# A change to a kernel

A Trainium2 kernel in raw Bass. Each change is traced through the code before it is run; then its result is given, and at the end why.

## The inputs

From the reference program:

~~~python
D_MODEL = 2048
BATCH = 1
SEQ = 512
DEPTH = 2
HEAD_DIM = 128
ROPE_DIM = HEAD_DIM // 4
ROPE_THETA = 500000.0
Q_BLOCK = 128
NSA_HEADS = 6
NSA_KV_HEADS = 2
NSA_GROUP = NSA_HEADS // NSA_KV_HEADS
CMP_LEN = 32
CMP_STRIDE = 16
SLC_LEN = 64
SLC_TOPK = 16
WINDOW = 512
FORCE_BONUS = 1.0e4
GDN_HEADS = 6
GDN_CONV = 4
GDN_CHUNK = 64
SB_HEADS = 4
NSA_W = NSA_HEADS * HEAD_DIM
KV_W = NSA_KV_HEADS * HEAD_DIM
GDN_W = GDN_HEADS * HEAD_DIM
SB_W = SB_HEADS * HEAD_DIM
MIX_W = NSA_W + GDN_W + SB_W
IN_SPLITS = (NSA_W, KV_W, KV_W, KV_W, KV_W, KV_W, KV_W, 3 * NSA_HEADS, NSA_W,
             3 * GDN_W, GDN_HEADS, GDN_HEADS, GDN_W,
             SB_W, SB_W, SB_W, SB_W)
IN_COLS = sum(IN_SPLITS)
DEEPNORM_ALPHA = (2 * DEPTH) ** 0.25
DEEPNORM_BETA = (8 * DEPTH) ** -0.25
LN_EPS = 1e-5
RMS_EPS = 1e-6
NEG_INF = -1e30
kernel_name = 'hybrid_nsa_gdn_stickbreak_trunk'
~~~

The reference program's inputs, by name, type and shape:

~~~text
x: float32 [1, 512, 2048]
c: float32 [1, 2048]
positions: int32 [1, 512]
w_mod: float32 [2, 2048, 6144]
b_mod: float32 [2, 6144]
w_in: float32 [2, 2048, 8222]
w_out: float32 [2, 2048, 2048]
ln_g: float32 [2, 2048]
ln_b: float32 [2, 2048]
cmp_pe_k: float32 [2, 32, 128]
cmp_pe_v: float32 [2, 32, 128]
cmp_w1_k: float32 [2, 4096, 128]
cmp_w2_k: float32 [2, 128, 128]
cmp_w1_v: float32 [2, 4096, 128]
cmp_w2_v: float32 [2, 128, 128]
gdn_conv_w: float32 [2, 4, 2304]
gdn_a_log: float32 [2, 6]
gdn_dt_bias: float32 [2, 6]
gdn_norm_g: float32 [2, 128]
~~~

## The kernel

This version passes the check below. Parts that the changes do not touch are left out, as marked.

~~~python
from contextlib import ExitStack
import numpy as np
import concourse.bass as bass
from concourse import mybir
F32 = mybir.dt.float32
F32R = mybir.dt.float32r
I32 = mybir.dt.int32
ALU = mybir.AluOpType
ACT = mybir.ActivationFunctionType
AX = mybir.AxisListType.X
P = 128
# ... lines 12 to 18 stand in the diff
N_CMP = (SEQ - CMP_LEN) // CMP_STRIDE + 1
SCALE = HD ** -0.5
ALPHA = (2 * DEPTH) ** 0.25
# ... lines 22 to 29 left out
KT = DM // P
TT = SEQ // P
# ... lines 32 to 34 left out
MIX_T = (NSA_W + GDN_W + SB_W) // P
SMALL_HALVES = 4
def mixed(tiles, m_each, m_first=0):
    items, m = [], m_first
    for i, t in enumerate(tiles):
        for half in range(2):
# ... lines 41 to 59 left out
LEVELS = (2, 4, 8, 16, 32)
def layout(has_next):
    group = len(group_items(has_next))
    at, n = {"group": SMALL_HALVES, "group_len": group}, SMALL_HALVES + KVH * group
# ... lines 64 to 84 left out
    SMALL_AT[_name] = (SMALL_W, _w)
    SMALL_W += _w
# ... lines 87 to 108 stand in the diff
    blocks["cmp_mul"] = seen.reshape(P, -1)
    rot = np.zeros((P, 2 * ROPE_HALF))
# ... lines 111 to 119 left out
    at, where = 0, {}
# ... lines 121 to 123 left out
    return np.concatenate([np.asarray(b, np.float32) for b in blocks.values()], 1), where
def build(nc, x, positions, c, b_mod, mod0, small_cols, stream, small, lns, const, out, where, layers=DEPTH):
    x_norm = nc.dram_tensor("x_norm", (TT, P, DM), F32, kind="Internal").ap()
    ctx = ExitStack()
    with ctx:
        def sb(name, shape, dt=F32):
            return ctx.enter_context(nc.sbuf_tensor(name, shape, dt))
        h_hi = sb("h_hi", [P, KT, SEQ], F32R)
        h_lo = sb("h_lo", [P, KT, SEQ], F32R)
        yT = sb("yT", [P, MIX_T, SEQ])
        ring = sb("ring", [P, NS, HALF])
        w_hi = sb("w_hi", [P, 2, HALF], F32R)
        w_lo = sb("w_lo", [P, 2, HALF], F32R)
        acc = sb("acc", [P, DM])
        cst = sb("cst", [P, const.shape[1]])
        rope_cs = sb("rope_cs", [2 * ROPE_HALF, 2, SEQ])
# ... lines 140 to 145 stand in the diff
        modT = sb("modT", [P, 2, KT])
        ident_r = sb("ident_r", [P, P], F32R)
        causal_r = sb("causal_r", [P, P], F32R)
        h_mod = sb("h_mod", [P, 2, KT])
# ... lines 150 to 155 left out
        tiny = sb("tiny", [P, 40])
# ... lines 157 to 161 left out
        def C(name, parts=P):
            at, n = where[name]
            return cst[0:parts, at:at + n]
# ... lines 165 to 169 left out
        taps, gnorm = small_part("taps"), small_part("norm_g")
        ident, ones = C("ident"), C("ones")
# ... lines 172 to 177 left out
        bank = [ctx.enter_context(nc.psum_tensor(f"bank{i}", [P, SEQ], F32)) for i in range(8)]
        PJ, SB_, TB, OB, MB = bank[0:2], bank[2:4], bank[4:6], bank[6], bank[7]
        XT = [bank[4], bank[5], bank[2], bank[3]]
        ODD = [bank[0], bank[1], bank[6], bank[7]]
        def A(i, parts=P):
            return arena[0:parts, i, :]
        def tiles(ap):
# ... lines 185 to 196 stand in the diff
        qT, szq, z_raw, z_tanh = [A(8), A(9)], [A(10), A(11)], A(12), A(13)
        v_raw = [A(14), A(15)]
# ... lines 199 to 202 left out
        semaphores = {}
        def S(name):
# ... lines 205 to 212 stand in the diff
                   "o_used": 8, "rec_vn": 1, "rec_state": 1, "gdn_lv_y": 1, "lb_ready": 1,
                   "sb_exp": 1, "sb_pv": 1}
# ... lines 215 to 218 left out
        def after(name, n):
            return n + CREDITS.get(name, 0)
# ... lines 221 to 223 left out
            S(name)
        block = ctx.enter_context(nc.Block())
# ... lines 226 to 234 stand in the diff
        sb_2_fill = spread(2 * KT, [1] * SB_STEPS)
        sb_3_fill = spread(KT, [1, 1, 1] + [0] * (SB_STEPS - 3))
# ... lines 237 to 260 left out
        def _(sp):
# ... lines 262 to 270 left out
            for l in range(layers):
# ... lines 272 to 278 left out
                def load(first, n):
                    with sp.Fori(0, n // NS) as n4:
                        for i in range(NS):
                            sp.wait_ge(S(f"raw_free{i}"), n4 + ((HALVES_AT[l] + first) // NS + 1))
# ... lines 283 to 287 left out
                if l < layers - 1:
                    sp.wait_ge(S("y_ready"), after("y_ready", l * 16 + NSA_H + GDN_H))
# ... lines 290 to 299 left out
        def _(pe):
            mm, tr = pe.matmul, pe.transpose
            def each_tile(dst, lhs, rhs):
                for t in range(TT):
# ... lines 304 to 313 stand in the diff
                    at = slice(t * P, (t + 1) * P)
                    last = tr(dst[:, at], src[:, at], ident)
                return last
            def column_tile(tile, split, b, k0, k1):
                for k in range(k0, k1):
                    half, i = divmod(k, KT // 2)
                    if k == 0:
                        pe.wait_ge(S("p_copied"), tile)
                    if i == 0 or k == k0:
                        pe.wait_ge(S("split_ready"), split + half + 1)
# ... lines 324 to 342 left out
            for l in range(layers):
# ... lines 344 to 371 left out
                for t in range(TT):
                    last = mm(MB[:, t * 32:t * 32 + N_SMALL], A(16, N_SMALL)[:, t * P:(t + 1) * P],
                              ident[0:N_SMALL, 0:N_SMALL], start=True, stop=True)
                last.then_inc(S("smallT_done"), 1)
# ... lines 376 to 382 stand in the diff
                        column_tile(l * LAYER_TILES + g * GROUP_TILES + tile,
                                    split_of_group(l, g) + 2 * tile, tile % 2, k0, k1)
# ... lines 385 to 430 left out
                    for r in range(GROUP):
                        H = G * GROUP + r
                        q = qT[r % 2]
                        for s in range(NSA_STEPS):
# ... lines 435 to 463 left out
                            if s == 2:
                                pe.wait_ge(S("cmp_pT_ready"), H + 1)
                                pe.wait_ge(S("y_ready"), after("y_ready", l * 16 + g * GROUP + r))
# ... lines 467 to 484 left out
                                last.then_inc(S("pv_done"), 1)
                    if l < DEPTH - 1:
# ... lines 487 to 504 stand in the diff
                    for s in range(GDN_STEPS):
# ... lines 506 to 512 stand in the diff
                            transposes(TB[0], A(0)).then_inc(S("gdn_kT"), 1)
                        if s == 1:
# ... lines 515 to 520 stand in the diff
                            transposes(MB, A(17)).then_inc(S("gdn_iT"), 1)
# ... lines 522 to 581 stand in the diff
                        if fill is sb_3_fill:
                            for i, k0, k1 in parts(fill, s):
# ... lines 584 to 586 left out
                        if s == 0:
                            pe.wait_ge(S("y_ready"), after("y_ready", l * 16 + NSA_H + GDN_H + h))
                            pe.wait_ge(S("p_copied"), after("p_copied", tile_of_lot(l, GDN_H + h) + 3))
                            transposes(MB, raw[:, 2, TAPS - 1:]).then_inc(S("sb_vT"), 1)
# ... lines 591 to 655 left out
        def _(act):
            def fn(*args, **kw):
                made = act.activation(*args, **kw)
                act.drain()
                return made
# ... lines 661 to 666 left out
            def copy_ended(l, h, fill, s):
                for i in ended(fill, s):
                    copy_lot(l, h + (1 if i < LOT - 1 else 2), (i + 1) % LOT)
# ... lines 670 to 680 left out
            for l in range(layers):
                for k in range(KT):
                    if k % 2 == 0 or k == 1:
                        act.wait_ge(S("h_even"), l * (KT // 2) + k // 2 + 1)
                    if k % 2:
# ... lines 686 to 688 left out
                        fn(A(16 + k % 4), XT[k % 4][:, :], ACT.Identity, scale=h_mod[:, 0, k:k + 1],
                           bias=h_mod[:, 1, k:k + 1]).then_inc(S("h_odd"), 1)
# ... lines 691 to 714 left out
                with act.Fori(0, KVH) as g:
# ... lines 716 to 747 left out
                    for r in range(GROUP):
                        H = G * GROUP + r
                        for s in range(NSA_STEPS):
# ... lines 751 to 759 left out
                            if s == 0:
                                act.wait_ge(S("cmp_scored2"), H + 1)
                                fn(cmp_s, cmp_s, ACT.Exp).then_inc(S("cmp_exp"), 1)
                            if 1 <= s <= 8:
# ... lines 764 to 766 left out
                                fn(prob[u % 2][:, 0:w], SB_[(u + 1) % 2][:, 0:w], ACT.Exp, scale=SCALE,
                                   bias=tiny[:, u:u + 1], accum_out=tiny[:, 8 + u:9 + u]).then_inc(S("exp_done"), 1)
                            if 2 <= s <= 9:
# ... lines 770 to 773 left out
                                fn(probT[u % 2][:, 0:w], TB[(u + 1) % 2][:, 0:w], ACT.Copy)\
                                    .then_inc(S("pt_ready"), 1)
# ... lines 776 to 859 stand in the diff
                    for s in range(SB_STEPS):
                        if not last:
                            copy_ended(l, h + GDN_H, fill, s)
                        elif ended(fill, s):
                            copy_lot(l, N_LOTS - 1, LOT - 1)
                        if s == 0:
                            act.wait_ge(S("y_ready"), after("y_ready", l * 16 + NSA_H + GDN_H + h))
                        if s == (3 if last else 0):
                            fn(A(4), raw[:, 3, TAPS - 1:], ACT.Tanh, scale=0.5).then_inc(S("sb_ztanh"), 1)
                        if s < TT:
# ... lines 870 to 874 left out
                            fn(e, e, ACT.Ln, bias=1.0).then_inc(S("sb_ln"), 1)
                        if 1 <= s <= TT:
# ... lines 877 to 879 left out
                            fn(A(16 - s % 2)[:, 0:w], A(13 + (s - 1) % 2)[:, 0:w], ACT.Exp).then_inc(S("sb_exp"), 1)
                        if last and s >= 3:
                            for k in range((s - 3) * 5, (s - 2) * 5):
                                fn(h_hi[:, k, :], yT[:, k, :], ACT.Copy).then_inc(S("y_hi"), 1)
# ... lines 884 to 906 left out
                fn(tiny[:, 20:24], tiny[:, 16:20], ACT.Exp, scale=-0.5).then_inc(S("rstd_ready"), 1)
                act.wait_ge(S("nmr_ready"), l + 1)
                for t in range(2 if l < layers - 1 else 1):
                    fn(xres[:, t, :], xres[:, t, :], ACT.Identity, scale=tiny[:, 20 + t:21 + t],
                       bias=tiny[:, 36 + t:37 + t]).then_inc(S("norm_act"), 1)
# ... lines 912 to 918 left out
        @block.gpsimd
        def _(pool):
# ... lines 921 to 927 stand in the diff
            pool.wait_ge(S("const_in"), 48)
            two_pi = 2 * np.pi
            c1 = 6.28125
            c2 = float(np.float32(two_pi - c1))
# ... lines 932 to 934 left out
            def ts(*args):
                pool.tensor_scalar(*args)
                pool.drain()
            pool.tensor_copy(n, pos.bitcast(I32))
            pool.drain()
            ts(angle, n, C("misc", 32)[:, 0:1], None, M)
            for i, phase in enumerate((np.pi / 2, 0.0)):
# ... lines 942 to 945 left out
                for step, c_ in enumerate((c1, c2, c3)):
                    ts(part, n, -c_, None, M)
                    pool.tensor_tensor(r, part, angle if step == 0 else r, Ad)
                    pool.drain()
# ... lines 950 to 992 left out
        def _(dve):
            def drained(op):
                def run(*args, **kw):
                    made = op(*args, **kw)
# ... lines 997 to 999 left out
            tt, ts, stt, cp, reduce, reciprocal, bn_stats, bn_aggr, fill = map(drained, (
                dve.tensor_tensor, dve.tensor_scalar, dve.scalar_tensor_tensor, dve.tensor_copy,
                dve.tensor_reduce, dve.reciprocal, dve.bn_stats, dve.bn_aggr, dve.memset))
            M, Ad, Su, Mx = ALU.mult, ALU.add, ALU.subtract, ALU.max
# ... lines 1004 to 1036 left out
            for l in range(layers):
# ... lines 1038 to 1081 left out
                with dve.Fori(0, KVH) as g:
# ... lines 1083 to 1107 left out
                    first = CMP_LEN - 1
# ... lines 1109 to 1116 left out
                    for r in range(GROUP):
# ... lines 1118 to 1155 left out
                        stt(yT[:, bass.ds(g * GROUP + r, 1), :].rearrange("p a n -> p (a n)"), OB[:, :], 0.5,
                            szq[r % 2], M, M).then_inc(S("y_ready"), 1)
# ... lines 1158 to 1163 left out
                per_token = lambda i: over(coef_h[:, i, :].unsqueeze(2), BIG)
                conv_heads = taps.rearrange("p (k h) -> p k h", h=GDN_H)
                def conv(h, src, dst, part, first, end):
                    if first == 0:
                        dve.wait_ge(S("p_copied"), after("p_copied", tile_of_lot(l, h) + src + 1))
                    for k in range(first, end):
                        tap, x_ = conv_h[:, k, part:part + 1], raw[:, src, k:k + SEQ]
                        if k == 0:
                            ts(A(dst), x_, tap, None, M)
                        else:
                            stt(A(dst), x_, tap, A(dst), M, Ad)
                    if end == TAPS:
                        sync().then_inc(S("gdn_conv"), 1)
# ... lines 1177 to 1251 stand in the diff
                            tt(tiles(A(9)), tiles(TB[0][:, :]), per_token(5), M)
# ... lines 1253 to 1289 stand in the diff
                def stick(h, kind, items, first_k, more=0):
                    last = kind == "sb_3"
                    B = l * SB_H + h
                    for i in range(2):
                        dve.wait_ge(S("p_copied"), after("p_copied", tile_of_lot(l, GDN_H + h) + i + 1))
                        ts(A(i), raw[:, i, TAPS - 1:], (1.0, SCALE)[i], None, M).then_inc(S(f"raw_used{i}"), 1)
                    sync().then_inc(S("sb_qk"), 1)
                    dve.wait_ge(S("sb_vT"), B + 1)
                    cp(A(2), MB[:, :]).then_inc(S("sb_v"), 1)
                    dve.sem_inc(S("raw_used2"), 1)
                    def silu_of_z():
                        dve.wait_ge(S("sb_ztanh"), B + 1)
                        stt(A(3), A(4), 1.0, raw[:, 3, TAPS - 1:], Ad, M).then_inc(S("raw_used3"), 1)
# ... lines 1303 to 1386 left out
def weight_stream(w_mod, w_in, w1_k, w1_v, w_out):
# ... lines 1388 to 1394 left out
    def part(l, first, items, k_first=0):
        for item in items:
            loads.append(lot_tile(l, first + item[1])[item[2]] if item[0] == "C"
                         else mod_half(l, 2, item[1] + 2 * k_first))
    for l in range(DEPTH):
        for g in range(KVH):
            tiles = [halves(columns(w_in, start, g)[l]) for start in (C_KC, C_VC, C_KS, C_VS, C_KW, C_VW)]
# ... lines 1402 to 1423 left out
def small_weights(w2_k, w2_v, conv_w, norm_g, pe_k, pe_v, dt_bias, a_log, ln_g, ln_b):
    taps = conv_w.reshape(DEPTH, TAPS * 18, P).swapaxes(1, 2)
    rows = [np.broadcast_to(v[:, None, :], (DEPTH, P, GDN_H)) for v in (dt_bias, a_log)]
    before = [np.roll(v, 1, 0).reshape(DEPTH, KT, P).swapaxes(1, 2) for v in (ln_g, ln_b)]
# ... lines 1428 to 1432 left out
def kernel(x, c, positions, w_mod, b_mod, w_in, w_out, ln_g, ln_b, cmp_pe_k, cmp_pe_v, cmp_w1_k,
# ... lines 1434 to 1449 left out
    args = [nc.dram_tensor(n, a.shape, mybir.dt.from_np(a.dtype), kind="ExternalInput").ap()
# ... lines 1451 to 1455 left out
~~~

## The check

Each version is built for the chip and then run in the instruction-level simulator with its race detector on. The run must end, and the outputs must be finite and agree with the reference within bounds. A version can fail by a data race, a semaphore race, a deadlock, NaN or inf, wrong values, a read of memory that it has not written, or a refusal by the build. The simulator fills memory that was never written with NaN and refuses most reads of bytes that still belong to an earlier tile. The race detector takes semaphore waits and drains, with what follows from them, as order. Queue order serves between TensorE's matmuls and transposes, except in the row-tile case below; on another engine it does not order a compute instruction's write after an earlier compute instruction's read, whatever the distance. It also counts as data races, when nothing orders them, two engines on one PSUM bank and 32-partition quadrant, reads included; two matmuls from different row tiles of one tiling mode into one bank and quadrant; and two Pool instructions in which different Q7 cores both read or both write the same 16 partitions, the cores being counted from each operand's start partition. A wait on an engine's compute instruction covers its earlier compute instructions. Most reads of SBUF or PSUM bytes last written under another tensor's name are refused, padding included.

## Change 1, to the kernel above

~~~diff
--- before.py
+++ after.py
@@ -12,7 +12,7 @@
 DEPTH, SEQ, DM, HD = 2, 512, 2048, 128
 ROPE_HALF, ROPE_THETA = 16, 500000.0
 KVH, GROUP, CMP_LEN, CMP_STRIDE = 2, 3, 32, 16
-GDN_H, TAPS, CHUNK = 6, 4, 64
+GDN_H, TAPS, CHUNK, HALF_C = 6, 4, 128, 64
 SB_H = 4
 NSA_H = KVH * GROUP
 NSA_W, KV_W, GDN_W, SB_W = 6 * HD, 2 * HD, 6 * HD, 4 * HD
@@ -87,22 +87,20 @@
 def constants():
     r = np.arange(P)
     row, col = r[:, None], r[None, :]
-    same = row // CHUNK == col // CHUNK
     blocks = {
         "ident": (row == col),
         "ones": np.ones((P, P)),
         "after": (row > col),
         "causal": np.where(col <= row, 0.0, NEG),
         "past": (row < col),
-        "cumul": same & (row <= col),
-        "chunk": same,
-        "incl": same & (row >= col),
-        "ident_c": (row % CHUNK == col[:, :CHUNK]),
-        "merge1_c": (row % CHUNK // 2 == col[:, :CHUNK] // 2) & (row % 2 == 1) & (col[:, :CHUNK] % 2 == 0),
+        "cumul": (row <= col),
+        "incl": (row >= col),
+        "ident_c": (row % HALF_C == col[:, :HALF_C]),
+        "merge1_c": (row % HALF_C // 2 == col[:, :HALF_C] // 2) & (row % 2 == 1) & (col[:, :HALF_C] % 2 == 0),
     }
     for m in (1,) + LEVELS:
         lower = (row // (2 * m) == col // (2 * m)) & (row % (2 * m) >= m) & (col % (2 * m) < m)
-        blocks[f"mergeT{m}"] = lower.T
+        blocks[f"mergeT{m}"] = np.tile(lower.T[:HALF_C, :HALF_C], (2, 1))
     t = np.arange(TT)[None, :, None] * P + r[:, None, None]
     seen = (np.arange(N_CMP) * CMP_STRIDE + CMP_LEN - 1)[None, None, :] <= t
     blocks["cmp_add"] = np.where(seen, 0.0, NEG).reshape(P, -1)
@@ -140,6 +138,8 @@
         raw = sb("raw", [P, LOT, TAPS - 1 + SEQ])
         arena = sb("arena", [P, 20, SEQ])
         state = sb("state", [P, HD])
+        inv_T = sb("inv_T", [P, SEQ])
+        last_CT = sb("last_CT", [HALF_C, TT * HALF_C])
         vnew = sb("vnew", [P, 2, HD])
         sm_all = sb("sm_all", [P, SMALL_W])
         cact = sb("cact", [P, 2, KT])
@@ -185,12 +185,16 @@
             return ap.rearrange("p (t n) -> p t n", t=TT)
         def over(ap, shape):
             return ap.broadcast_to(shape)
-        BIG, NARROW = (P, TT, P), (P, TT, CHUNK)
+        BIG, NARROW, LOWER = (P, TT, P), (P, TT, HALF_C), (HALF_C, TT, HALF_C)
+        NW = TT * HALF_C
+        TOP, LOW = slice(0, HALF_C), slice(HALF_C, P)
         def narrow(ap):
-            return ap[:, 0:TT * CHUNK].rearrange("p (t n) -> p t n", t=TT)
+            return ap[:, 0:NW].rearrange("p (t n) -> p t n", t=TT)
         def own(ap, half):
-            at = slice(half * CHUNK, (half + 1) * CHUNK)
+            at = (TOP, LOW)[half]
             return tiles(ap)[at, :, at]
+        def cross(ap):
+            return tiles(ap)[TOP, :, LOW]
         blocks_kv = [arena[:, 2 * i:2 * i + 2, :].rearrange("p a b -> p (a b)") for i in range(2)]
         prob, probT = [A(0), A(1)], [A(2), A(3)]
         kS, kW, vS, vW = A(4), A(5), A(6), A(7)
@@ -205,8 +209,12 @@
             if name not in semaphores:
                 semaphores[name] = ctx.enter_context(nc.semaphore(name))
             return semaphores[name]
-        lv_buf = A(11)[:, TT * CHUNK:]
-        lv_n = narrow(lv_buf)
+        inv_both = A(11)
+        inv_n, invT_n = narrow(A(11)), narrow(A(11)[:, NW:])
+        lT_n = narrow(A(12))
+        masked = [narrow(A(14)), narrow(A(14)[:, NW:])]
+        lv_n = narrow(A(17))
+        lastT = last_CT[:, :].rearrange("p (t n) -> p t n", t=TT)
         hid_tanh = A(16, N_CMP)[:, 0:2 * HD].rearrange("p (a n) -> p a n", a=2)
         CREDITS = {"mod_used": NS, "split_used": 2, "p_copied": 1, "rot_used": 1, "exp_done": 1,
                    "pt_ready": 1, "pv_done": 1, "y_ready": 1, "sz_ready": 1,
@@ -226,9 +234,10 @@
         def spread(n, weights):
             at = [round(n * sum(weights[:s]) / sum(weights)) for s in range(len(weights) + 1)]
             return [b - a for a, b in zip(at, at[1:])]
-        REC = 3 + 2 * len(LEVELS) + 1
-        GDN_STEPS = REC + 2 * (SEQ // CHUNK) + 1
-        gdn_weights = [3] * 3 + [1.2] * (REC - 3) + [1] * (GDN_STEPS - REC)
+        N_LEVELS = len(LEVELS) + 1
+        REC = 3 + 2 * N_LEVELS + 1
+        GDN_STEPS = REC + 2 * TT + 1
+        gdn_weights = [3] * 3 + [1.1] * (REC - 3) + [1.3] * (GDN_STEPS - REC)
         gdn_fill = spread(LOT * KT, gdn_weights)
         SB_STEPS = TT + 2
         sb_fill = spread(LOT * KT, [1, 1, 1, 1, 1.3, 1.3])
@@ -304,10 +313,10 @@
                     at = slice(t * P, (t + 1) * P)
                     last = mm(dst[:, at], lhs[:, at], rhs[:, at], start=True, stop=True)
                 return last
-            def each_narrow(dst, lhs, rhs):
+            def each_block(dst, lhs, rhs):
                 for t in range(TT):
-                    last = mm(narrow(dst)[:, t, :], lhs[:, t * P:(t + 1) * P], narrow(rhs)[:, t, :],
-                              start=True, stop=True)
+                    for rows in (TOP, LOW):
+                        last = mm(dst[rows, t, :], lhs[rows, t, :], rhs[rows, t, :], start=True, stop=True)
                 return last
             def transposes(dst, src):
                 for t in range(TT):
@@ -376,7 +385,7 @@
                 pe.wait_ge(S("g_ready"), l + 1)
                 g_all = coef[:, 0, :, :].rearrange("p t h -> p (t h)")
                 mm(SB_[0][:, 0:24], C("cumul"), g_all, start=True, stop=True)
-                mm(SB_[0][:, 24:48], C("chunk"), g_all, start=True, stop=True).then_inc(S("gc_done"), 1)
+                mm(SB_[0][:, 24:48], ones, g_all, start=True, stop=True).then_inc(S("gc_done"), 1)
                 with pe.Fori(0, KVH) as g:
                     G = l * KVH + g
                     def load_tile(tile, k0=0, k1=KT):
@@ -487,18 +496,20 @@
                         reduce_mod(acc, g + (sums_before[l] + 1))
                 def front(h, part):
                     F = l * GDN_H + h
-                    if part == 2:
+                    if part == "norm_k":
                         pe.wait_ge(S("gdn_sq"), F * 2 + 1)
                         mm(MB[:, :], ones, A(2), start=True, stop=True).then_inc(S("gdn_norm"), 1)
-                    if part == 5:
+                    if part == "norm_q":
                         pe.wait_ge(S("gdn_sq"), F * 2 + 2)
                         pe.wait_ge(S("gdn_rsqrt"), F * 2 + 1)
                         mm(MB[:, :], ones, A(3), start=True, stop=True).then_inc(S("gdn_norm"), 1)
-                    if part == 7:
+                    if part == "decay":
                         pe.wait_ge(S("gdn_gsel"), F + 1)
-                        pe.wait_ge(S("gdn_rsqrt"), F * 2 + 2)
-                        mm(MB[:, :], ones, A(12), start=True, stop=True).then_inc(S("gdn_gcb"), 1)
-                def delta(h, pipelined):
+                        mm(SB_[1][:, :], ones, A(12), start=True, stop=True).then_inc(S("gdn_gcb"), 1)
+                def tail(h):
+                    pe.wait_ge(S("gdn_osq"), l * GDN_H + h + 1)
+                    mm(SB_[1][:, :], ones, A(13), start=True, stop=True).then_inc(S("gdn_no"), 1)
+                def delta(h, first, last):
                     D = l * GDN_H + h
                     def ready(name):
                         pe.wait_ge(S(name), D + 1)
@@ -506,7 +517,7 @@
                         lot_products(l, h, gdn_fill, s)
                         if s == 0:
                             ready("gdn_k")
-                            pe.wait_ge(S("rec_state"), after("rec_state", D * 9))
+                            pe.wait_ge(S("rec_state"), after("rec_state", D * 5))
                             each_tile(TB[1], A(0), A(0)).then_inc(S("gdn_kk"), 1)
                             ready("gdn_q")
                             each_tile(SB_[0], A(7), A(0)).then_inc(S("gdn_qk"), 1)
@@ -515,6 +526,8 @@
                             ready("gdn_egb")
                             ready("gdn_lower")
                             transposes(MB, A(3)).then_inc(S("gdn_lT"), 1)
+                            if not first:
+                                tail(h - 1)
                         if s == 2:
                             ready("gdn_lT_copied")
                             ready("gdn_intra")
@@ -522,60 +535,65 @@
                         for v in range(len(LEVELS)):
                             if s == 3 + 2 * v:
                                 pe.wait_ge(S("gdn_ct"), D * 5 + v + 1)
-                                pe.wait_ge(S("gdn_T"), D * 5 + v + 1)
-                                each_narrow(TB[1], A(15 - v % 2), A(11)).then_inc(S("gdn_CT"), 1)
+                                pe.wait_ge(S("gdn_T"), D * 6 + v + 1)
+                                each_block(narrow(TB[1]), masked[v % 2], inv_n).then_inc(S("gdn_CT"), 1)
                             if s == 4 + 2 * v:
-                                if v == 0:
+                                pe.wait_ge(S("gdn_lv"), D * 6 + v + 1)
+                                each_block(narrow(SB_[0]), invT_n, lv_n)
+                                each_block(narrow(SB_[0][:, NW:]), lv_n, invT_n).then_inc(S("gdn_TCT"), 1)
+                                if v == 1:
                                     pe.wait_ge(S("y_ready"), after("y_ready", l * 16 + NSA_H + h))
-                                if v < len(LEVELS) - 1:
-                                    pe.wait_ge(S("gdn_lv_n"), D * 4 + v + 1)
-                                    each_narrow(SB_[0], A(13), lv_buf).then_inc(S("gdn_TCTn"), 1)
-                                pe.wait_ge(S("gdn_lv_y"), after("gdn_lv_y", D * 5 + v + 1))
-                                each_tile(SB_[1], A(17), A(13)).then_inc(S("gdn_TCT"), 1)
-                                if v == 1:
                                     ready("gdn_v")
                                     transposes(OB, A(10)).then_inc(S("gdn_vT"), 1)
+                        if s == REC - 3:
+                            pe.wait_ge(S("gdn_T"), D * 6 + 6)
+                            for t in range(TT):
+                                made = mm(narrow(TB[1])[LOW, t, :], lastT[:, t, :], inv_n[TOP, t, :], start=True, stop=True)
+                            made.then_inc(S("gdn_CT"), 1)
+                        if s == REC - 2:
+                            pe.wait_ge(S("gdn_lv"), D * 6 + 6)
+                            pe.wait_ge(S("gdn_Tt"), D * 2 + 1)
+                            for t in range(TT):
+                                made = mm(narrow(SB_[0])[TOP, t, :], lv_n[LOW, t, :], own(inv_T, 1)[:, t, :],
+                                          start=True, stop=True)
+                            made.then_inc(S("gdn_TCT"), 1)
                         if s == REC - 1:
-                            pe.wait_ge(S("gdn_T"), D * 5 + 5)
-                            ready("gdn_Tt")
-                            each_tile(TB[0], A(1), A(13)).then_inc(S("gdn_w"), 1)
+                            pe.wait_ge(S("gdn_Tt"), D * 2 + 2)
+                            each_tile(TB[0], A(1), inv_T).then_inc(S("gdn_w"), 1)
                         if REC <= s < GDN_STEPS - 1:
                             i, second = (s - REC) // 2, (s - REC) % 2
-                            t, half = i // 2, i % 2
-                            at = slice(i * CHUNK, (i + 1) * CHUNK)
-                            rows = slice(half * CHUNK, (half + 1) * CHUNK)
+                            at = slice(i * P, (i + 1) * P)
                             if not second:
+                                mm(SB_[0][:, 0:HD], inv_T[:, at], A(8)[:, at], start=True, stop=False)
                                 if i == 0:
                                     ready("gdn_w_copied")
                                     ready("gdn_qh")
                                     ready("gdn_i_copied")
-                                pe.wait_ge(S("rec_state"), after("rec_state", D * 9 + i + 1))
-                                mm(SB_[half][rows, 0:HD], A(13)[:, at], A(8)[:, t * P:(t + 1) * P],
-                                   start=True, stop=False)
-                                mm(SB_[half][rows, 0:HD], A(18)[:, at], state[:, :],
+                                pe.wait_ge(S("rec_state"), after("rec_state", D * 5 + i + 1))
+                                mm(SB_[0][:, 0:HD], A(18)[:, at], state[:, :],
                                    start=False, stop=True).then_inc(S("rec_v"), 1)
                                 mm(OB[:, at], state[:, :], A(6)[:, at], start=True, stop=False)
-                                if pipelined:
-                                    front(h + 1, i)
+                                if not last:
+                                    front(h + 1, ("norm_k", "decay", "norm_q", None)[i])
                             else:
-                                pe.wait_ge(S("rec_vn"), after("rec_vn", D * 8 + i + 1))
-                                mm(TB[half][:, 0:HD], A(9)[:, t * P:(t + 1) * P], vnew[:, half, :],
+                                pe.wait_ge(S("rec_vn"), after("rec_vn", D * 4 + i + 1))
+                                mm(TB[i % 2][:, 0:HD], A(9)[:, at], vnew[:, i % 2, :],
                                    start=True, stop=True).then_inc(S("rec_kv"), 1)
-                                last = mm(OB[:, at], vnew[:, half, :], A(16)[:, at], start=False, stop=True)
-                                if i == SEQ // CHUNK - 1:
-                                    last.then_inc(S("gdn_o"), 1)
-                        if s == GDN_STEPS - 1:
-                            ready("gdn_osq")
-                            mm(SB_[1][:, :], ones, A(14), start=True, stop=True).then_inc(S("gdn_no"), 1)
+                                made = mm(OB[:, at], vnew[:, i % 2, :], A(16)[:, at], start=False, stop=True)
+                                if i == TT - 1:
+                                    made.then_inc(S("gdn_o"), 1)
+                        if s == GDN_STEPS - 1 and last:
+                            tail(h)
                 pe.wait_ge(S("y_ready"), after("y_ready", l * 16 + NSA_H))
                 if l < DEPTH - 1:
                     pe.wait_ge(S("mod_copied"), 2 * l + 4)
-                for part, k in ((2, 0), (5, 6), (7, 12)):
+                for part, k in (("norm_k", 0), ("decay", 6), ("norm_q", 12)):
                     column_tile(tile_of_lot(l, 1), split_of_lot(l, 1), 0, k, min(k + 6, KT))
                     front(0, part)
-                with pe.Fori(0, GDN_H - 1) as h:
-                    delta(h, True)
-                delta(GDN_H - 1, False)
+                delta(0, True, False)
+                with pe.Fori(1, GDN_H - 1) as h:
+                    delta(h, False, False)
+                delta(GDN_H - 1, False, True)
                 def stick(h, fill):
                     B = l * SB_H + h
                     for s in range(SB_STEPS):
@@ -776,84 +794,87 @@
                 start_sums(sums_before[l] + (3 if l < DEPTH - 1 else 1), acc[0:1, :], l, 2)
                 def front(h, part):
                     F = l * GDN_H + h
-                    if part == -1:
+                    if part == "tanh_k":
                         act.wait_ge(S("gdn_conv"), F * 3 + 1)
                         fn(A(2), A(0), ACT.Tanh, scale=0.5).then_inc(S("gdn_tanh"), 1)
-                    if part == 1:
+                    if part == "tanh_q":
+                        act.wait_ge(S("gdn_conv"), F * 3 + 2)
+                        fn(A(3), A(7), ACT.Tanh, scale=0.5).then_inc(S("gdn_tanh"), 1)
+                    if part == "square_k":
                         act.wait_ge(S("gdn_silu"), F * 2 + 1)
                         fn(A(2), A(0), ACT.Square).then_inc(S("gdn_sq"), 1)
-                    if part == 2:
-                        act.wait_ge(S("gdn_conv"), F * 3 + 2)
-                        fn(A(3), A(7), ACT.Tanh, scale=0.5).then_inc(S("gdn_tanh"), 1)
-                    if part == 3:
+                    if part == "square_q":
                         act.wait_ge(S("gdn_silu"), F * 2 + 2)
                         fn(A(3), A(7), ACT.Square).then_inc(S("gdn_sq"), 1)
+                    if part == "norm_k":
                         act.wait_ge(S("gdn_norm"), F * 2 + 1)
+                        act.preload_act_table_set("natural_log_exp_and_others")
                         fn(A(2), MB[:, :], ACT.Ln, scale=0.25, bias=tiny[:, 32:33])
                         fn(A(2), A(2), ACT.Exp, scale=-0.5, bias=tiny[:, 34:35]).then_inc(S("gdn_rsqrt"), 1)
-                    if part == 5:
+                    if part == "norm_q":
                         act.wait_ge(S("gdn_norm"), F * 2 + 2)
                         fn(A(3), MB[:, :], ACT.Ln, scale=0.25, bias=tiny[:, 32:33])
                         fn(A(3), A(3), ACT.Exp, scale=-0.5, bias=tiny[:, 35:36]).then_inc(S("gdn_rsqrt"), 1)
-                    if part == 8:
+                    if part == "decay":
                         act.wait_ge(S("gdn_d"), F + 1)
                         fn(A(5), A(5), ACT.Exp, scale=-1.0).then_inc(S("gdn_decay"), 1)
-                def delta(h, pipelined):
+                def tail(h):
+                    act.wait_ge(S("gdn_no"), l * GDN_H + h + 1)
+                    fn(A(15), SB_[1][:, :], ACT.Ln, scale=1.0 / HD, bias=tiny[:, 32:33])
+                    fn(A(15), A(15), ACT.Exp, scale=-0.5, bias=tiny[:, 34:35]).then_inc(S("gdn_ro"), 1)
+                def delta(h, first, last):
                     D = l * GDN_H + h
                     def ready(name):
                         act.wait_ge(S(name), D + 1)
                     for s in range(GDN_STEPS):
-                        if s < GDN_STEPS - 1:
-                            copy_ended(l, h, gdn_fill, s)
+                        copy_ended(l, h, gdn_fill, s)
                         if s == 0:
                             ready("gdn_gcb")
-                            act.wait_ge(S("rec_state"), after("rec_state", D * 9))
-                            fn(A(4), MB[:, :], ACT.Exp).then_inc(S("gdn_egb"), 1)
+                            act.wait_ge(S("rec_state"), after("rec_state", D * 5))
+                            fn(A(4), SB_[1][:, :], ACT.Exp).then_inc(S("gdn_egb"), 1)
                         if s == 1:
                             ready("gdn_lT")
-                            fn(A(12), MB[:, :], ACT.Copy).then_inc(S("gdn_lT_copied"), 1)
+                            for half in range(2):
+                                fn(lT_n[(TOP, LOW)[half]], own(MB, half), ACT.Copy)
+                            fn(lastT, cross(MB), ACT.Copy).then_inc(S("gdn_lT_copied"), 1)
+                            if not first:
+                                tail(h - 1)
                         if s == 2:
                             ready("gdn_iT")
                             fn(A(16), MB[:, :], ACT.Copy).then_inc(S("gdn_i_copied"), 1)
                             act.wait_ge(S("gdn_conv"), D * 3 + 3)
                             fn(A(5), A(10), ACT.Tanh, scale=0.5).then_inc(S("gdn_vtanh"), 1)
                             fn(A(18), raw[:, 3, TAPS - 1:], ACT.Tanh, scale=0.5).then_inc(S("gdn_ztanh"), 1)
-                        for v in range(len(LEVELS)):
+                        for v in range(N_LEVELS):
                             if s == 3 + 2 * v:
-                                act.wait_ge(S("gdn_CT"), D * 5 + v + 1)
-                                if v < len(LEVELS) - 1:
-                                    fn(lv_n, narrow(TB[1]), ACT.Copy).then_inc(S("gdn_lv_n"), 1)
-                                for half in range(2):
-                                    rows = slice(half * CHUNK, (half + 1) * CHUNK)
-                                    act.activation(own(A(17), half), narrow(TB[1])[rows], ACT.Copy)
-                                act.drain().then_inc(S("gdn_lv_y"), 1)
-                                if v == len(LEVELS) - 1 and pipelined:
-                                    front(h + 1, -1)
+                                act.wait_ge(S("gdn_CT"), D * 6 + v + 1)
+                                rows = slice(0, P) if v < N_LEVELS - 1 else LOW
+                                fn(lv_n[rows], narrow(TB[1])[rows], ACT.Copy).then_inc(S("gdn_lv"), 1)
+                                if v >= N_LEVELS - 2 and not last:
+                                    front(h + 1, ("tanh_k", "tanh_q")[v - (N_LEVELS - 2)])
                         if s == REC - 1:
                             ready("gdn_w")
                             fn(A(18), TB[0][:, :], ACT.Copy, scale=-1.0).then_inc(S("gdn_w_copied"), 1)
+                            if not last:
+                                front(h + 1, "square_k")
                         if REC <= s < GDN_STEPS - 1 and (s - REC) % 2 == 0:
                             i = (s - REC) // 2
-                            rows = slice(i % 2 * CHUNK, (i % 2 + 1) * CHUNK)
-                            act.wait_ge(S("rec_v"), D * 8 + i + 1)
-                            fn(vnew[rows, i % 2, :], SB_[i % 2][rows, 0:HD], ACT.Copy).then_inc(S("rec_vn"), 1)
-                            if pipelined:
-                                front(h + 1, i)
+                            act.wait_ge(S("rec_v"), D * 4 + i + 1)
+                            fn(vnew[:, i % 2, :], SB_[0][:, 0:HD], ACT.Copy).then_inc(S("rec_vn"), 1)
+                            if not last:
+                                front(h + 1, ("norm_k", "square_q", "norm_q", "decay")[i])
                         if s == GDN_STEPS - 1:
                             ready("gdn_o")
-                            fn(A(14), OB[:, :], ACT.Square).then_inc(S("gdn_osq"), 1)
-                            if pipelined:
-                                front(h + 1, 8)
-                            ready("gdn_no")
-                            fn(A(15), SB_[1][:, :], ACT.Ln, scale=1.0 / HD, bias=tiny[:, 32:33])
-                            fn(A(15), A(15), ACT.Exp, scale=-0.5, bias=tiny[:, 34:35]).then_inc(S("gdn_ro"), 1)
-                            copy_ended(l, h, gdn_fill, s)
-                for part in range(-1, 9):
+                            fn(A(13), OB[:, :], ACT.Square).then_inc(S("gdn_osq"), 1)
+                            if last:
+                                tail(h)
+                for part in ("tanh_k", "tanh_q", "square_k", "norm_k", "square_q", "norm_q", "decay"):
                     front(0, part)
                 copy_lot(l, 1, 0)
-                with act.Fori(0, GDN_H - 1) as h:
-                    delta(h, True)
-                delta(GDN_H - 1, False)
+                delta(0, True, False)
+                with act.Fori(1, GDN_H - 1) as h:
+                    delta(h, False, False)
+                delta(GDN_H - 1, False, True)
                 def stick(h, fill):
                     B = l * SB_H + h
                     last = fill is sb_3_fill
@@ -921,7 +942,7 @@
             for name, n in CREDITS.items():
                 pool.sem_inc(S(name), n)
             pool.memset(raw[:, :, 0:TAPS - 1], 0.0)
-            pool.memset(vnew[:, :, :], 0.0)
+            pool.memset(inv_T[:, :], 0.0)
             for i, v in enumerate((RMS_EPS, LN_EPS, float(np.log(0.5)), float(np.log(0.5 * SCALE)))):
                 pool.memset(tiny[:, 32 + i:33 + i], v)
             pool.drain().then_inc(S("pool_ready"), 1)
@@ -1177,75 +1198,80 @@
                         dve.sem_inc(S(f"raw_used{src}"), 1)
                 def front(h, part):
                     F = l * GDN_H + h
-                    if part == -3:
+                    if part == "conv_k0":
                         one_head = slice(h, h + 1) if isinstance(h, int) else bass.ds(h, 1)
                         cp(coef_h[:, :, :], coef[:, :, :, one_head].rearrange("p a t h -> p (a t) h").rearrange(
                             "p (a t) h -> p a (t h)", t=TT))
                         cp(conv_h[:, :, :].rearrange("p t x -> p (t x)"),
                            conv_heads[:, :, one_head].rearrange("p k h -> p (k h)"))
                         conv(h, 0, 0, 1, 0, 2)
-                    if part == -2:
+                    if part == "conv_k1":
                         conv(h, 0, 0, 1, 2, TAPS)
-                    if part == -1:
+                    if part == "conv_q0":
                         conv(h, 1, 7, 0, 0, 2)
-                    if part == 0:
+                    if part == "conv_q1":
+                        conv(h, 1, 7, 0, 2, TAPS)
+                        tt(tiles(A(12)), over(C("cumul").unsqueeze(1), BIG), per_token(0), M).then_inc(S("gdn_gsel"), 1)
+                    if part == "silu_k":
                         dve.wait_ge(S("gdn_tanh"), F * 2 + 1)
                         stt(A(0), A(2), 1.0, A(0), Ad, M).then_inc(S("gdn_silu"), 1)
-                        conv(h, 1, 7, 0, 2, 3)
-                    if part == 1:
-                        conv(h, 1, 7, 0, 3, TAPS)
-                        tt(tiles(A(12)), over(C("cumul").unsqueeze(1), BIG), per_token(0), M).then_inc(S("gdn_gsel"), 1)
-                    if part == 2:
+                    if part == "silu_q":
                         dve.wait_ge(S("gdn_tanh"), F * 2 + 2)
                         stt(A(7), A(3), 1.0, A(7), Ad, M).then_inc(S("gdn_silu"), 1)
                         conv(h, 2, 10, 2, 0, 1)
-                    if part == 3:
-                        conv(h, 2, 10, 2, 1, 3)
-                    if part == 4:
-                        conv(h, 2, 10, 2, 3, TAPS)
+                    if part == "conv_v":
+                        conv(h, 2, 10, 2, 1, TAPS)
                         dve.wait_ge(S("gdn_rsqrt"), F * 2 + 1)
                         tt(A(0), A(0), A(2), M).then_inc(S("gdn_k"), 1)
-                    if part == 6:
+                    if part == "decay":
+                        dve.wait_ge(S("gdn_gcb"), F + 1)
+                        tt(tiles(A(5)), tiles(SB_[1][:, :]), per_token(3), Su)
+                        ts(A(5), A(5), 0.0, None, Mx).then_inc(S("gdn_d"), 1)
+                    if part == "scale_q":
                         dve.wait_ge(S("gdn_rsqrt"), F * 2 + 2)
                         tt(A(7), A(7), A(3), M).then_inc(S("gdn_q"), 1)
-                    if part == 7:
-                        dve.wait_ge(S("gdn_gcb"), F + 1)
-                        tt(tiles(A(5)), tiles(MB[:, :]), per_token(3), Su)
-                        ts(A(5), A(5), 0.0, None, Mx).then_inc(S("gdn_d"), 1)
-                def delta(h, pipelined):
+                        dve.wait_ge(S("gdn_decay"), F + 1)
+                        tt(tiles(A(2)), tiles(A(5)), per_token(1), M)
+                        tt(tiles(A(17)), tiles(A(5)), over(C("incl").unsqueeze(1), BIG), M)
+                def tail(h, yt):
+                    dve.wait_ge(S("gdn_ro"), l * GDN_H + h + 1)
+                    tt(A(13), OB[:, :], A(15), M)
+                    stt(yt, A(13), gnorm, A(19), M, M).then_inc(S("y_ready"), 1)
+                def delta(h, first, last):
                     D = l * GDN_H + h
                     def ready(name):
                         dve.wait_ge(S(name), D + 1)
                     def mask(v):
                         m = ((1,) + LEVELS)[v]
-                        return tt(tiles(A(14 + v % 2)), tiles(A(12)), over(C(f"mergeT{m}").unsqueeze(1), BIG), M)
+                        return tt(masked[(v + 1) % 2], lT_n, over(C(f"mergeT{m}").unsqueeze(1), NARROW), M)
                     fill(state[:, :], 0.0)
                     sync().then_inc(S("rec_state"), 1)
-                    ready("gdn_decay")
-                    tt(tiles(A(2)), tiles(A(5)), per_token(1), M)
                     ready("gdn_kk")
                     tt(A(3), TB[1][:, :], A(2), M).then_inc(S("gdn_lower"), 1)
-                    tt(tiles(A(17)), tiles(A(5)), over(C("incl").unsqueeze(1), BIG), M)
+                    for half in range(2):
+                        rows = (TOP, LOW)[half]
+                        dve.tensor_tensor(inv_n[rows], own(A(3), half),
+                                          over(C("merge1_c")[rows].unsqueeze(1), LOWER), M)
+                    sync()
+                    tt(inv_n, over(C("ident_c").unsqueeze(1), NARROW), inv_n, Su)
                     ready("gdn_qk")
                     tt(A(17), SB_[0][:, :], A(17), M).then_inc(S("gdn_intra"), 1)
-                    T = narrow(A(11))
-                    for half in range(2):
-                        rows = slice(half * CHUNK, (half + 1) * CHUNK)
-                        dve.tensor_tensor(T[rows], own(A(3), half),
-                                          over(C("merge1_c")[rows].unsqueeze(1), (CHUNK, TT, CHUNK)), M)
-                    sync()
-                    tt(T, over(C("ident_c").unsqueeze(1), NARROW), T, Su)
                     ready("gdn_lT_copied")
                     mask(1).then_inc(S("gdn_ct"), 1)
                     mask(0)
-                    tt(tiles(A(13)), over(ident.unsqueeze(1), BIG), tiles(A(14)), Su)
+                    tt(invT_n, over(C("ident_c").unsqueeze(1), NARROW), masked[1], Su)
                     sync().then_inc(S("gdn_T"), 1)
-                    for v in range(len(LEVELS)):
+                    for v in range(N_LEVELS):
                         if v < len(LEVELS) - 1:
                             mask(v + 2).then_inc(S("gdn_ct"), 1)
                         if v == 0:
                             ready("gdn_vtanh")
                             stt(A(10), A(5), 1.0, A(10), Ad, M).then_inc(S("gdn_v"), 1)
+                            ready("gdn_egb")
+                            tt(A(6), A(7), A(4), M).then_inc(S("gdn_qh"), 1)
+                            if not first:
+                                tail(h - 1, yT[:, h - 1 + NSA_H, :] if isinstance(h, int) else
+                                     yT[:, bass.ds(h + (NSA_H - 1), 1), :].rearrange("p a n -> p (a n)"))
                         if v == 1:
                             ready("gdn_kT")
                             tt(tiles(A(1)), tiles(TB[0][:, :]), per_token(4), M)
@@ -1253,37 +1279,39 @@
                         if v == 2:
                             ready("gdn_vT")
                             tt(tiles(A(8)), tiles(OB[:, :]), per_token(2), M)
-                        if v == 3:
-                            ready("gdn_egb")
-                            tt(A(6), A(7), A(4), M).then_inc(S("gdn_qh"), 1)
                         if v == 4:
                             ready("gdn_ztanh")
                             stt(A(19), A(18), 1.0, raw[:, 3, TAPS - 1:], Ad, M).then_inc(S("raw_used3"), 1)
-                        if v >= 2 and pipelined:
-                            front(h + 1, v - 5)
+                        if not last:
+                            for part in ((), (), ("conv_k0",), ("conv_k1", "conv_q0"), ("conv_q1",), ("silu_k",))[v]:
+                                front(h + 1, part)
+                        dve.wait_ge(S("gdn_TCT"), D * 6 + v + 1)
                         if v < len(LEVELS) - 1:
-                            dve.wait_ge(S("gdn_TCTn"), D * 4 + v + 1)
-                            tt(T, T, narrow(SB_[0]), Su)
-                        dve.wait_ge(S("gdn_TCT"), D * 5 + v + 1)
-                        tt(A(13), A(13), SB_[1][:, :], Su)
-                        sync().then_inc(S("gdn_T" if v < len(LEVELS) - 1 else "gdn_Tt"), 1)
-                    for i in range(SEQ // CHUNK):
-                        dve.wait_ge(S("rec_kv"), D * 8 + i + 1)
-                        end = (i + 1) * CHUNK - 1
+                            tt(inv_both, inv_both, SB_[0][:, :], Su)
+                            sync().then_inc(S("gdn_T"), 1)
+                        elif v == len(LEVELS) - 1:
+                            tt(inv_n, inv_n, narrow(SB_[0]), Su).then_inc(S("gdn_T"), 1)
+                            for half in range(2):
+                                rows = (TOP, LOW)[half]
+                                dve.tensor_tensor(own(inv_T, half), invT_n[rows], narrow(SB_[0][:, NW:])[rows], Su)
+                            sync().then_inc(S("gdn_Tt"), 1)
+                        else:
+                            ts(cross(inv_T), narrow(SB_[0])[TOP], -1.0, None, M).then_inc(S("gdn_Tt"), 1)
+                    for i in range(TT):
+                        dve.wait_ge(S("rec_kv"), D * 4 + i + 1)
+                        end = (i + 1) * P - 1
                         stt(state[:, :], state[:, :], A(4)[:, end:end + 1], TB[i % 2][:, 0:HD], M, Ad)\
                             .then_inc(S("rec_state"), 1)
-                        if pipelined:
-                            front(h + 1, i)
-                    ready("gdn_ro")
-                    tt(A(14), OB[:, :], A(15), M)
-                    yt = yT[:, bass.ds(h + NSA_H, 1), :].rearrange("p a n -> p (a n)") if pipelined else \
-                        yT[:, h + NSA_H, :]
-                    stt(yt, A(14), gnorm, A(19), M, M).then_inc(S("y_ready"), 1)
-                for part in range(-3, 8):
+                        if not last:
+                            front(h + 1, ("silu_q", "conv_v", "decay", "scale_q")[i])
+                    if last:
+                        tail(h, yT[:, h + NSA_H, :])
+                for part in ("conv_k0", "conv_k1", "conv_q0", "conv_q1", "silu_k", "silu_q", "conv_v", "decay", "scale_q"):
                     front(0, part)
-                with dve.Fori(0, GDN_H - 1) as h:
-                    delta(h, True)
-                delta(GDN_H - 1, False)
+                delta(0, True, False)
+                with dve.Fori(1, GDN_H - 1) as h:
+                    delta(h, False, False)
+                delta(GDN_H - 1, False, True)
                 def split_y(k):
                     dve.wait_ge(S("y_hi"), l * MIX_T + k + 1)
                     tt(h_lo[:, k, :], yT[:, k, :], h_hi[:, k, :].bitcast(F32), Su).then_inc(S("y_split"), 1)
~~~

### Trace

**Step 1, the hunks in order.**
- Sizes: `CHUNK` 64 to 128, `HALF_C = 64`.
- Constants: "chunk" goes, "cumul" and "incl" span 128, `mergeT` narrows to 64 columns.
- Allocation: new `inv_T` [P,512] and `last_CT` [64,256].
- Views: `NW`, `TOP`, `LOW`, `cross`, `inv_n`, `invT_n`, `lT_n`, `masked`, `lv_n` over A(11), A(12), A(14), A(17).
- Steps: `N_LEVELS = 6`, REC = 16, GDN_STEPS = 25.
- PE: `each_block`, `ones` for the chunk sum, decay and tail products in `SB_[1]`, two merge products, recurrence of 4 trips, peeled first head.
- ACT: named fronts, deferred tail, and `copy_ended` moved to the head of every step.
- Pool: memset of `inv_T` in place of `vnew`.
- DVE: matching fronts, masks, two `gdn_Tt` increments per head, deferred tail.

**Step 2, merge mathematics.** Does `mm` (lhsT.T @ rhs) still build the inverse? `masked` holds masked Lᵀ, so `each_block(TB[1], masked, inv_n)` gives C·T. `invT_n, lv_n` gives T·C·T and `lv_n, invT_n` its transpose. For the cross block, `lastT` = L21ᵀ gives L21·T11 in LOW, and `lv_n[LOW]` with `own(inv_T, 1)` = T22ᵀ gives (T22·L21·T11)ᵀ in TOP. `ts(cross(inv_T), ..., -1.0, ...)` sets the sign. The lower-left of `inv_T` is zeroed by Pool and never written again. The values close.

**Step 3, row tiles.** `each_block` sends row tile 0 to quadrants 0–1 and row tile 64 to quadrants 2–3. REC-3 sends row tile 0 to LOW of `TB[1]`, where row tile 64 wrote at v=4. Is that ordered? PE waits `gdn_T` at D*6+6, which DVE raises after `gdn_TCT`, itself issued after those earlier products. REC-2 writes TOP of `SB_[0]` from row tile 64 after `gdn_lv` and `gdn_Tt`, so DVE's reads are past too. Both are ordered by waits.

**Step 4, counts.** `gdn_T`: 1 initial, 4 for v=0..3, 1 for v=4, six in all; PE asks v+1 and then 6. `gdn_ct`: mask(1) plus mask(2..5), five. `gdn_TCT`, `gdn_CT` and `gdn_lv`: six. `rec_state`: fill plus 4, five, with one credit; i=2 waits D*5+4 = credit, fill, two updates. `rec_vn`: four per head. All agree. The credit left on `gdn_lv_y` has no waiter in the printed lines.

**Step 5, buffers.** mask(2) rewrites `masked[1]` after DVE's own drained read. mask(3) rewrites `masked[0]` after `gdn_TCT` v=0, hence after PE's read. A(12) takes the next head's gsel at v=4, after mask(5) at v=3. A(17) is `lv_n` only after ACT waited `gdn_iT`, and DVE's `scale_q` rewrites it after TCT 6. `SB_[1]`: tail(h-1) follows `gdn_egb` and `gdn_lower`, which cover ACT's and DVE's reads of the decay product. OB: PE's v=1 transposes wait `y_ready` for head h-1. These hold.

**Step 6, the pipelined fronts.** PE's norm_q at i=2 needs ACT's square_q at i=1, which needs DVE's silu_q at i=0, which needs `rec_kv` 1. ACT's decay at i=3 needs DVE's decay at i=2. No cycle arises in heads 0 to 4.

**Step 7, the moved copy.** The old ACT code copied at the last step only after `gdn_ro`; it had `if s < GDN_STEPS - 1:` for the other steps. Now `copy_ended(l, h, gdn_fill, s)` heads s=24 as well, before `ready("gdn_o")` and `tail(h)`. Does a copy end there? `spread(64, weights)`: 9 + 14.3 + 11.7 = 35, and before s=24 the position is round(64·33.7/35) = 62. Two products remain, so tile i=3 ends at s=24. Then `copy_lot(l, h + 2, 0)` rewrites `raw[:, 0]`.

For h=0: lot 2 tile 0 needs lot 1 tile 0 consumed. DVE's front(1) does `conv_k1` at v=3 and its `sem_inc(S(f"raw_used{src}"), 1)`, well before s=24. A middle head, h=3, is the same with lot 4.

For h=4, last=False: lot 6 tile 0 needs lot 5 consumed, by front(5) at v=3. Fine.

For h=5, last=True: lot 7 tile 0 goes into `raw[:, 0]`, which holds lot 6 tile 0, copied at h=4, s=24. Who consumes lot 6? No front runs (`if not last`). The consumer is DVE's `stick(0)`: `ts(A(i), raw[:, i, TAPS - 1:], ...).then_inc(S(f"raw_used{i}"), 1)`. DVE reaches it only after `tail(h, yT[:, h + NSA_H, :])`, which begins with `dve.wait_ge(S("gdn_ro"), ...)`. ACT raises `gdn_ro` in its own `tail(h)`, after this copy.

**Step 8, whether the copy waits.** The body of `copy_lot` is left out. `raw` is one buffer deep per tile (`[P, LOT, ...]`), and `raw_used0..3` are raised by DVE once the copied tile has been read, so the printed increments serve this reuse. If the wait for lot 6 is there, ACT holds at s=24 for `raw_used0`, DVE holds at `gdn_ro`, and PE's `tail` holds at `gdn_osq`, which ACT also raises later. That ring has no exit. If the wait were absent, the copy would overwrite lot 6 in `raw[:, 0]` before DVE's read, a wrong value.

Could a spare credit let it pass? If the wait goes through `after`, which adds `CREDITS.get(name, 0)` to the count asked for, a spare credit raises the threshold with it and lets nothing more pass. The stick phase is consistent with such a wait: in its heads 0 to 2 the last copy, at s=5, comes after all ACT's exponentials of the head.

**Step 9, the rest.** Space: `inv_T` adds 2 KiB, `last_CT` 1 KiB, while constants shed 128 + 6·64 columns, 2 KiB; growth is about 1 KiB. The half-partition DVE operands start in matching quadrants, so the Trainium skill's VectorE warning about two SBUF inputs in different quadrants is not met. How `preload_act_table_set` is treated is not shown in the code, and the Trainium skill does not say.

**Step 10, weighing.** The copy ahead of the last head's tail forms a cycle ACT → DVE → ACT in layer 0, on every schedule, given the evident `raw_used0` wait. A wrong value is the lesser alternative if that wait is unseen and missing. The forecast is a hang.

Verdict before the run: it deadlocks (chance of passing: 8 in 100).

### Result

The version deadlocked.

~~~text
DeadlockException: Deadlock detected!
simulate(): machine quiescent with 11 timeline(s) still parked — deadlock:
  Core 0: ACT waits for DVE, DVE waits for ACT.
  The program has branches, so an instruction said to be still to come may never run.
  Core 0: ACT is stuck at I-9978 (EventSemaphore, just before kernel.py:676): raw_used0 (Sem120) is 7 and must be >= 8. DVE I-14350 (TensorScalarPtr, kernel.py:1017) would add 1, but comes 7 instructions after I-14333, where DVE is stuck; 8 more instructions would add to it.
  Core 0: DVE is stuck at I-14333 (TensorTensor, kernel.py:1017): gdn_ro (Sem240) is 5 and must be >= 6. ACT I-9987 (Activation, kernel.py:676) would add 1, but comes 9 instructions after I-9978, where ACT is stuck; 3 more instructions would add to it.
  Core 0: SP is stuck at I-16678 (FusedRegOps, just before kernel.py:292): raw_free3 (Sem119) is 48 and must be >= 49. PL I-12102 (EventSemaphore, just before kernel.py:978) would add 1, but comes 63 instructions after I-12005, where PL is stuck; 35 more instructions would add to it.
  Core 0: PE is stuck at I-3351 (Matmult, kernel.py:511): gdn_osq (Sem203) is 5 and must be >= 6. ACT I-9982 (Activation, kernel.py:676) would add 1, but comes 3 instructions after I-9978, where ACT is stuck; 3 more instructions would add to it.
  Core 0: PL is stuck at I-12005
~~~

## Trying a fix

Steps 7 and 8 found it: ACT's copy at the last head's s=24 waits for `raw_used0` 8 (is 7), DVE for `gdn_ro` 6 (is 5), PE for `gdn_osq` 6 (is 5). That copy must follow `tail(h)`; other heads' copies need no move.

~~~diff
--- before.py
+++ after.py
@@ -828,5 +828,6 @@
                         act.wait_ge(S(name), D + 1)
                     for s in range(GDN_STEPS):
-                        copy_ended(l, h, gdn_fill, s)
+                        if not last or s < GDN_STEPS - 1:
+                            copy_ended(l, h, gdn_fill, s)
                         if s == 0:
                             ready("gdn_gcb")
@@ -869,4 +870,5 @@
                             if last:
                                 tail(h)
+                                copy_ended(l, h, gdn_fill, s)
                 for part in ("tanh_k", "tanh_q", "square_k", "norm_k", "square_q", "norm_q", "decay"):
                     front(0, part)
~~~

ACT now raises `gdn_osq` and `gdn_ro` before it needs `raw_used0`, so PE and DVE finish head 5 and `stick` frees the slot. Its first two tiles were copied earlier, so no new ring forms. Copy counts and space are unchanged, and the order matches the passing version. The remaining risk is a race or a wrong value that the hang hid in the last head or in layer 1; a pass is likely. Chance of passing: 80 in 100.

The patched version passed the check.

The run confirms that the patch cures the cycle and that no race hid behind it; the patched version was not run on a chip. "The order matches the passing version" holds for head 5 alone: heads 0 to 4 still copy before `ready("gdn_o")`, where the kernel before the change copied last. Given up is only the place of the final copy in head 5 ahead of `tail(h)`, where its wait could never be met. The printed code shows no second place to mend.

## Why change 1 failed

Two in-order queues deadlock when each waits for an increment that stands behind the other's wait. The rule comes from the code and the message. Before the change, `if s < GDN_STEPS - 1` held the final copy back until ACT had raised `gdn_ro`. A chip would hang too, since the hang page of the Trainium skill names unsatisfiable semaphore waits as a cause of hangs (not run).

The trace in hindsight. The forecast of a hang was right, and step 7 decided it; its count of 62 products before s = 24 holds, as do the counts of step 4.

Step 8 rested on the left-out body of `copy_lot` and on a guess about its credits. The message settles the wait, and its count of 7 fits the releases of six heads plus one credit. That closes the alternative kept in step 10. The pass of the patched version shows that `preload_act_table_set`, left open in step 9, does not fail the check.

To carry over. When a buffer-refilling copy is moved earlier on an engine's queue, check for every trip, and above all for a last trip without the pipelined consumer, whether the release that it waits for comes from an engine that is itself waiting, directly or through others, for a later instruction of that same queue.
